# A change to a kernel

A Trainium2 kernel in raw Bass. Each change is traced through the code before it is run; then its result is given, and at the end why.

## The inputs

From the reference program:

~~~python
D_MODEL = 1024
BATCH = 1
SEQ = 256
DEPTH = 4
CHUNK = 64
QBLOCK = 128
ROPE_THETA = 10000.0
EPS = 1e-6
N_MIXERS = 3
N_A = (DEPTH + 2) // 3
N_B = (DEPTH + 1) // 3
N_C = DEPTH // 3
A_WIDTH = D_MODEL
CONV_WIDTH = 3
B_HEADS = 16
B_HEAD_DIM = 64
B_WIDTH = B_HEADS * B_HEAD_DIM
IDX_HEADS = 8
IDX_DIM = 64
IDX_ROPE_DIM = 32
TOPK_MAX = 256
B_IN_COLS = 4 * B_WIDTH + IDX_HEADS * IDX_DIM + IDX_DIM + IDX_HEADS
C_HEADS = 16
C_Q_LORA = 384
C_KV_LORA = 256
C_NOPE = 64
C_ROPE = 32
C_V = 64
C_QK = C_NOPE + C_ROPE
C_WIDTH = C_HEADS * C_V
C_IN_COLS = C_Q_LORA + C_KV_LORA + C_ROPE + C_WIDTH
DEPTH_2 = 2
N_MIXERS_2 = 2
EXPAND = 2
D_INNER = EXPAND * D_MODEL
POOL_WINDOWS = (2, 4, 8, 16)
N_POOL_GROUPS = len(POOL_WINDOWS)
POOL_GROUP_DIM = D_INNER // N_POOL_GROUPS
SB_HEADS = 16
SB_QK_DIM = 64
SB_V_DIM = D_INNER // SB_HEADS
SB_QK_WIDTH = SB_HEADS * SB_QK_DIM
Q_BLOCK = 128
RMS_EPS = 1e-6
N_POOL_LAYERS = (DEPTH_2 + 1) // 2
N_SB_LAYERS = DEPTH_2 // 2
def setup_inputs(seed=0):
    out = dict(first_inputs(seed))
    for name, value in second_inputs(seed + 1).items():
        if name != "x":
            out[name + "_2"] = value
    return out
def setup_inputs(seed=0):
    import zlib
    import numpy as np
    out = dict(_drawn_inputs(seed))
    spreads = {}
    factors = {'b_norm': 2.781,
     'b_q_norm': 8.0,
     'b_k_norm': 8.0,
     'c_norm': 8.0,
     'c_q_lat_norm': 8.0,
     'c_kv_lat_norm': 8.0,
     'c_q_norm': 8.0,
     'c_k_norm': 8.0,
     'norm_g_2': 4.042,
     'pool_scale_2': 7.192,
     'norm_f_2': 2.712}
    for name, (base, spread) in spreads.items():
        noise = np.random.default_rng([zlib.crc32(name.encode()), seed]).standard_normal(out[name].shape)
        drawn = base * np.exp(spread * noise) if base else spread * noise
        out[name] = __import__('jax').numpy.asarray(drawn.astype(out[name].dtype))
    for name, factor in factors.items():
        out[name] = (out[name] * factor).astype(out[name].dtype)
    return out
~~~

## The kernel

This version passes the check below. Parts that the changes do not touch are left out, as marked.

~~~python
from contextlib import ExitStack
import numpy as np
import concourse.bass as bass
from concourse import mybir
F32 = mybir.dt.float32
F32R = mybir.dt.float32r
I32 = mybir.dt.int32
ACT = mybir.ActivationFunctionType
ALU = mybir.AluOpType
ds = bass.ds
P = 128
D = 1024
T = 256
NK = D // P
NT = T // P
# ... lines 16 to 21 left out
HEADS = 16
W384 = 384
# ... lines 24 to 26 left out
A0, B0, C0, A1, P0, S0, END = 0, 10, 22, 36, 46, 62, 78
# ... lines 28 to 32 left out
C_COLS = 703
def shape_constants():
# ... lines 35 to 38 left out
    for col, block, half, used in ((C_RB, 64, 32, 64), (C_RI, 64, 16, 32)):
# ... lines 40 to 56 left out
    count = np.stack([1.0 / np.minimum(np.arange(T) + 1, w) for w in (2, 4, 8, 16)]).astype(np.float32)
    head_sel = np.repeat(np.eye(HEADS), 64, 1).astype(np.float32)
    return c, chunk, stick, count.reshape(1, 4 * T), head_sel
class Chain:
    def __init__(self, eng, sem):
        self.eng, self.sem, self.n, self.reg, self.per = eng, sem, 0, None, 0
    def value(self):
        return self.n if self.reg is None else self.reg * self.per + self.n
    def link(self, ins):
        self.n += 1
        ins.then_inc(self.sem, 1)
        self.eng.wait_ge(self.sem, self.value())
# ... lines 69 to 74 left out
def build(nc, a, out):
    ctx = ExitStack()
    with ctx:
# ... lines 78 to 80 left out
        def put(name, shape, dt=F32):
            n = int(np.prod(shape[1:])) * 4
            offset = base[0]
            base[0] = (offset + n + 31) // 32 * 32
            return at(name, shape, dt, offset)
# ... lines 86 to 90 left out
        xh, xl = put("xh", [P, NK, T], F32R), put("xl", [P, NK, T], F32R)
        yh_at = base[0]
        yh, yl = put("yh", [P, NK, T], F32R), put("yl", [P, NK, T], F32R)
# ... lines 94 to 96 left out
        arena = put("arena", [P, 48, T])
        tile_bytes = 4 * T
        y2h = at("y2h", [P, NK, T], F32R, arena_at)
        y2l = at("y2l", [P, NK, T], F32R, arena_at + 8 * tile_bytes)
# ... lines 101 to 104 left out
        xrow = at("xrow", [P, NT, D], F32, arena_at)
        grow = at("grow", [P, 2, P], F32, arena_at + 22 * tile_bytes)
        vB = at("vB", [P, NT, 1024], F32, arena_at + 16 * tile_bytes)
        vC = at("vC", [P, NT, 1024], F32, arena_at + 32 * tile_bytes)
        vS = at("vS", [P, NT, 2048], F32, arena_at + 16 * tile_bytes)
# ... lines 110 to 113 left out
        count = at("count", [P, 4 * T], F32, arena_at + 43 * tile_bytes)
        cst = put("cst", [P, C_COLS])
        ident, ones, tri = (cst[:, c:c + P] for c in (C_ID, C_ONE, C_TRI))
# ... lines 117 to 120 left out
        pick = put("pick", [P, W384])
        r = put("r", [P, T])
        r2 = put("r2", [P, T])
# ... lines 124 to 130 stand in the diff
        assert base[0] <= 229344, base[0]
        acc = ctx.enter_context(nc.psum_tensor("acc", [P, 4, 512], F32))
        aux = ctx.enter_context(nc.psum_tensor("aux", [P, 4, 512], F32))
        sems = {}
        def sem(name):
            if name not in sems:
                sems[name] = ctx.enter_context(nc.semaphore(name))
            return sems[name]
        landed = [sem("landed0"), sem("landed1")]
        hi_ready, lo_ready = sem("hi_ready"), sem("lo_ready")
        unit_done = sem("unit_done")
# ... lines 142 to 147 stand in the diff
        for u in range(C0 + 4, C0 + 8):
            shapes[u] = (3, 384)
# ... lines 150 to 153 left out
        for first in (A0 + 8, B0 + 10, C0 + 12, A1 + 8):
            shapes[first] = shapes[first + 1] = (4, 1024)
        for first in (P0 + 12, S0 + 12):
            for u in range(first, first + 4):
                shapes[u] = (4, 1024)
        def unit_shape(u):
            return shapes.get(u, (8, 512))
# ... lines 161 to 166 stand in the diff
        def _(sp):
            def load(u, pieces):
                if u >= 2:
                    free_slot(sp, u)
                for dst, src in pieces:
                    sp.dma_start(dst, src).then_inc(landed[u % 2], 16)
# ... lines 173 to 176 left out
            def plain(u, w, k0, c0):
                k, c = unit_shape(u)
                if k % 4 == 0:
                    cuts = [(i * k // 4, k // 4, 0, c) for i in range(4)]
                else:
                    cuts = [(0, k, i * c // 4, c // 4) for i in range(4)]
                load(u, [(slot(u, k, c)[:, ka:ka + kn, ca:ca + cn], rows(w, k0 + ka, kn, c0 + ca, cn))
                         for ka, kn, ca, cn in cuts])
            def conv_layer(u0, j):
                src = a["a_w_in"][j].rearrange("(k p) (s c) -> s p k c", p=P, s=4)
                def step(b, f, guard):
                    dst = slot(b, 8, 512)
                    if guard is not None:
                        sp.wait_ge(lo_ready, guard)
# ... lines 191 to 196 left out
                else:
                    for b in range(2):
                        step(b, b, 2 * (u0 + b) - 2)
                with sp.Fori(1, 4) as i:
                    for b in range(2):
# ... lines 202 to 207 stand in the diff
            u, dst = B0 + 1, slot(B0 + 1, 8, 136)
            load(u, [(dst[:, :, 0:64], rows(w, 0, 8, 4608, 64)), (dst[:, :, 64:128], rows(w, 0, 8, 4608, 64)),
                     (dst[:, 0:4, 128:136], rows(w, 0, 4, 4672, 8)), (dst[:, 4:8, 128:136], rows(w, 4, 4, 4672, 8))])
# ... lines 211 to 226 left out
            for g in range(4):
                plain(P0 + 3 * g, a["pool_w_in_2"][0], 0, 512 * g)
                plain(P0 + 3 * g + 1, a["pool_w_in_2"][0], 0, 2048 + 512 * g)
# ... lines 230 to 237 stand in the diff
                sp.wait_ge(sem("row_ready"), 2 * t + 2)
                sp.dma_start(out[0, t * P:(t + 1) * P, :], yrow[:, t, :]).then_inc(sem("stored"), 16)
            sp.wait_ge(sem("stored"), 16 * NT)
        @block.scalar
# ... lines 242 to 250 stand in the diff
            act.dma_start(head_sel[:, :], a["head_sel"]).then_inc(sem("sel_in"), 16)
            act.wait_ge(sem("grow_clear"), 1)
# ... lines 253 to 270 left out
            def split(u, part=(0, 1)):
                cut, end = half_cut(u)
                if 0 in part:
                    act.wait_ge(landed[u % 2], 64 * (u // 2 + 1))
                    if u >= 2:
                        act.wait_ge(unit_done, u - 1)
                    split_half(u % 2, 0, cut)
                if 1 in part:
                    split_half(u % 2, cut, end)
# ... lines 280 to 296 left out
            def conv_layer(u0, m):
# ... lines 298 to 308 left out
                y0 = y_count[0]
# ... lines 310 to 333 left out
            def head_root(count, buf):
                act.wait_ge(sem("hms_ready"), count)
                A(buf, buf, ACT.Sqrt).then_inc(sem("hsd_ready"), 1)
            squares(sqy[:, 0:4, :], arena[:, 0:4, :], 1)
            split(B0 + 4)
            for h in range(8):
# ... lines 340 to 342 left out
                A(relu[h % 2][:, :], aux[:, 1 + h % 2, 0:W384], ACT.Relu).then_inc(sem("idx_relu"), 1)
# ... lines 344 to 346 left out
            squares(sqy[:, 0:4, :], arena[:, 8:12, :], 3)
            head_root(1, work[0:16, 4, 0:T])
# ... lines 349 to 363 stand in the diff
                A(arena[:, t:t + n, :], arena[:, t:t + n, :], ACT.Silu).then_inc(sem("z_ready"), 1)
            silu(24, 4, 1)
            split(B0 + 10)
            silu(28, 4, 2)
            split(B0 + 11)
# ... lines 369 to 391 stand in the diff
            split(C0)
# ... lines 393 to 397 left out
            for n in range(5):
                act.wait_ge(sem("lat_raw"), n // 2 + 1)
                A(arena[:, 8 + n, :], arena[:, n, :], ACT.Square).then_inc(sem("lat_sq"), 1)
# ... lines 401 to 403 left out
            A(arena[:, 5:7, :], arena[:, 5:7, :], ACT.Sqrt).then_inc(sem("lsd_ready"), 1)
# ... lines 405 to 423 left out
                  ACT.Copy).then_inc(sem("v_ready"), 1)
# ... lines 425 to 441 left out
            for g in range(4):
# ... lines 443 to 447 left out
                A(ph[:, :, :], pad[2][:, :, 16:16 + T], ACT.Copy).then_inc(sem("ph_ready"), 1)
                act.wait_ge(sem("z_raw"), 4 + g + 1)
                A(arena[:, 39:43, :], arena[:, 39:43, :], ACT.Silu).then_inc(sem("z_ready"), 1)
                split(u + 3)
                y_count[0] += 1
                dst = (yh if g < 2 else y2h)[:, 4 * (g % 2):4 * (g % 2) + 4, :]
# ... lines 454 to 459 left out
            split(S0 + 1)
            root(5)
            split(S0 + 2)
# ... lines 463 to 476 stand in the diff
                    me.link(A(l, z, ACT.Abs))
                    me.link(A(l, l, ACT.Exp, scale=-1.0))
                    A(l, l, ACT.Ln, bias=1.0).then_inc(sem("ln_ready"), 1)
                if 1 <= i <= HEADS:
                    h = i - 1
                    act.wait_ge(sem("expo_ready"), h + 1)
# ... lines 483 to 490 stand in the diff
            split(S0 + 15)
# ... lines 492 to 494 left out
            for t in range(NT):
                for c in range(2):
                    act.wait_ge(sem("out_psum"), 2 * t + c + 1)
                    A(yrow[:, t, 512 * c:512 * c + 512], acc[:, 2 * t + c, :], ACT.Copy,
                      scale=rT[:, 4 + t:5 + t]).then_inc(sem("row_ready"), 1)
        @block.vector
        def _(dve):
            me = Chain(dve, sem("dve_chain"))
            V = nc.vector
            TT, TS, STT = V.tensor_tensor, V.tensor_scalar, V.scalar_tensor_tensor
            def split_half(b, lo, hi):
                TT(wlo[b][:, lo:hi], raw[b][:, lo:hi], whi[b][:, lo:hi].bitcast(F32), ALU.subtract)\
                    .then_inc(lo_ready, 1)
            def split(u):
                cut, end = half_cut(u)
                dve.wait_ge(hi_ready, 2 * u + 1)
                split_half(u % 2, 0, cut)
                dve.wait_ge(hi_ready, 2 * u + 2)
                split_half(u % 2, cut, end)
# ... lines 514 to 522 stand in the diff
                        V.tensor_copy(dst, src).then_inc(sem("x_ready"), 1)
                    else:
                        TT(dst, src, dst, ALU.add).then_inc(sem("x_ready"), 1)
# ... lines 526 to 536 left out
            def factor(m, square=False, spread=True):
                dve.wait_ge(sem("ssq_done"), m + 1)
                TS(rT[:, 0:2], aux[:, 0, 0:2], 1.0 / D, EPS, ALU.mult, ALU.add).then_inc(sem("ms_ready"), 1)
# ... lines 540 to 546 left out
                me.link(V.tensor_copy(r[:, :], aux[:, 1, 0:T]))
                if square:
                    TT(r2[:, :], r[:, :], r[:, :], ALU.mult).then_inc(sem("r2_ready"), 1)
# ... lines 550 to 559 stand in the diff
                        ins = STT(dst, src, scale, rb, ALU.mult, ALU.mult)
                ins.then_inc(sem(name), 1)
# ... lines 562 to 567 left out
            def conv_layer(u0, j2, k):
# ... lines 569 to 572 left out
                def step(b, j, u):
                    dve.wait_ge(unit_done, u + 1)
# ... lines 575 to 640 left out
            for h in range(8):
                dve.wait_ge(sem("idx_relu"), h + 1)
                for t, (lo, hi) in enumerate(((0, P), (P, W384))):
                    w, src = wi[:, t, h:h + 1], relu[h % 2]
# ... lines 645 to 703 left out
            def gate(t, z0, bank, n):
                dve.wait_ge(sem("pv_done"), n)
                if gate_n[0]:
                    dve.wait_ge(sem("yl_ready"), gate_n[0])
                TT(ytmp[:, :], acc[:, bank, 0:T], arena[:, z0 + t, :], ALU.mult).then_inc(sem("y_ready"), 1)
                gate_n[0] += 1
# ... lines 710 to 721 stand in the diff
                        ins.then_inc(sem("logits"), 1)
# ... lines 723 to 732 stand in the diff
            renorm(2, G_C)
            split(C0 + 1)
            factor(2)
            dve.wait_ge(unit_done, C0 + 1)
            for c in range(2):
                TT(arena[:, 2 * c:2 * c + 2, :], two(acc[:, c, :]), rb, ALU.mult).then_inc(sem("lat_raw"), 1)
            split(C0 + 2)
            dve.wait_ge(unit_done, C0 + 2)
# ... lines 741 to 744 left out
            TS(arena[K4, 39, :], arena[K4, 38, :], G[K4, G_CK:G_CK + 1], None, ALU.mult).then_inc(sem("krg"), 1)
# ... lines 746 to 804 left out
            for g in range(4):
# ... lines 806 to 816 left out
                    dve.wait_ge(sem("yl_ready"), 32 + g)
                    dve.wait_ge(sem("pl_ready"), g)
                src = 0
                for n in range(g + 1):
                    w, lo = 2 ** n, 2 ** (n + 1) - 1
                    dst = 1 + n % 2
                    me.link(TT(pad[dst][:, :, lo:16 + T], pad[src][:, :, lo:16 + T],
                               pad[src][:, :, lo - w:16 + T - w], ALU.add))
                    src = dst
# ... lines 826 to 832 left out
                ins.then_inc(sem("z_raw"), 1)
                split(u + 3)
                dve.wait_ge(unit_done, u + 3)
                dve.wait_ge(sem("z_ready"), 4 + g + 1)
# ... lines 837 to 845 left out
            split(S0)
            renorm(5, G_N2 + 8)
            split(S0 + 1)
# ... lines 849 to 867 stand in the diff
                        dve.wait_ge(sem("a_ready"), i - 1)
                    TT(work[:, i % 2, :], aux[:, i % 2, 0:W384], mask[:, :], ALU.add).then_inc(sem("zs_ready"), 1)
                if 1 <= i <= HEADS:
                    h = i - 1
                    dve.wait_ge(sem("ln_ready"), h + 1)
                    l = work[:, 2 + h % 2, :]
                    STT(l, work[:, h % 2, :], 0.0, l, ALU.max, ALU.add).then_inc(sem("sp_ready"), 1)
# ... lines 875 to 883 stand in the diff
            split(S0 + 14)
            split(S0 + 15)
# ... lines 886 to 892 left out
        def _(pool):
            TT = nc.gpsimd.tensor_tensor
            me = Chain(pool, sem("pool_chain"))
            nc.gpsimd.memset(grow[:, :, :], 1.0).then_inc(sem("grow_clear"), 1)
            yl_n = [0]
            def y_low(dst, src, high):
                yl_n[0] += 1
                pool.wait_ge(sem("yh_ready"), yl_n[0])
                TT(dst, src, high.bitcast(F32), ALU.subtract).then_inc(sem("yl_ready"), 1)
            def conv_layer(k):
# ... lines 903 to 908 left out
                y0 = yl_n[0]
# ... lines 910 to 917 left out
                        .then_inc(sem("yl_ready"), 1)
# ... lines 919 to 921 left out
            def rope(tile, cos, rows, raw_sem, count):
                n = rope_n[0]
                pool.wait_ge(sem(raw_sem), count)
# ... lines 925 to 928 left out
                TT(tile, ropeA[rows, n % 2, :], work[rows, 2 + n % 2, 0:T], ALU.add).then_inc(sem("rope_done"), 1)
                rope_n[0] += 1
            ALL, K4, Q4 = slice(0, P), slice(64, 96), slice(0, 96)
            pool.wait_ge(sem("table_ready"), 4)
            for n in range(5):
# ... lines 934 to 960 stand in the diff
                ins = nc.gpsimd.memset(pad[i][:, :, 0:16], 0.0)
            ins.then_inc(sem("pad_clear"), 1)
            mid = slice(16, 16 + T)
            for g in range(4):
# ... lines 965 to 967 left out
                hi, lo = (yh, yl) if g < 2 else (y2h, y2l)
                y_low(lo[:, rows, :], pad[1][:, :, mid], hi[:, rows, :])
            pool.dma_start(mask[:, :], a["stick_mask"]).then_inc(sem("stick_in"), 16)
            for h in range(HEADS):
                hi, lo = (yh, yl) if h < 8 else (xh, xl)
# ... lines 973 to 975 left out
        def _(pe):
            def mm(out_, lhsT, rhs, start, stop=False):
                return nc.tensor.matmul(out_, lhsT, rhs, start=start, stop=stop, skip_group_check=True)
            def three(out_, wh, wl, h, l, start):
                mm(out_, wh, h, start)
                mm(out_, wh, l, False)
                return mm(out_, wl, h, False)
# ... lines 983 to 992 stand in the diff
                        pe.wait_ge(lo_ready, 2 * u + 2)
                    if before:
# ... lines 995 to 1002 stand in the diff
            def x_wait(m, extra=None):
                def before(k):
                    pe.wait_ge(sem("xl_ready"), 8 * m + k + 1)
                    if k == 6:
                        square_sums(m)
# ... lines 1008 to 1016 left out
            def spread(m):
                pe.wait_ge(sem("rt_ready"), m + 1)
                for t in range(NT):
                    ins = mm(aux[:, 1, t * P:t * P + P], rT[:, 4 + t:5 + t].broadcast_to([P, P]), ident, True)
# ... lines 1021 to 1026 stand in the diff
            nc.tensor.transpose(acc[:, 0, P:P + 18], grow[0:18, 1, :], ident[0:18, 0:18]).then_inc(sem("g_psum"), 1)
            pe.wait_ge(sem("x_in"), 32)
            for n in range(NK):
# ... lines 1030 to 1035 stand in the diff
                    if b == 0:
                        spread(m)
                whv, wlv = zip(*(w_view(b, 8, 512) for b in range(2)))
                with pe.Fori(1, 4) as i:
                    for b in range(2):
                        pe.wait_ge(sem("acc_free"), i * 2 + (8 * k + b - 1))
                        for kt in range(8):
                            if kt in (0, 4):
                                pe.wait_ge(lo_ready, i * 4 + (2 * (u0 + b) + 1 + kt // 4))
                            for n in range(4):
                                ins = three(acc_tile(b, n), whv[b][:, kt, P * n:P * n + P],
# ... lines 1047 to 1055 stand in the diff
            u = B0 + 1
            wh, wl = w_view(u, 8, 136)
            for k in range(8):
                if k in (0, 4):
                    pe.wait_ge(lo_ready, 2 * u + 1 + k // 4)
                three(acc_tile(1, 0), wh[:, k, 0:P], wl[:, k, 0:P], xh[:, k, :], xl[:, k, :], k == 0)
                for t in range(NT):
                    tok = slice(t * P, t * P + P)
                    ins = three(acc[:, 3, 8 * t:8 * t + 8], xh[:, k, tok], xl[:, k, tok], wh[:, k, 128:136],
                                wl[:, k, 128:136], k == 0 and t == 0)
            ins.then_inc(unit_done, 1)
            rot_n = [0]
            def rotate(tile, rot, rows, out_rows, wait, count):
# ... lines 1069 to 1075 left out
            def taken(name, count):
                pe.wait_ge(sem(name), count)
# ... lines 1078 to 1083 left out
            for h in range(8):
# ... lines 1085 to 1090 left out
                mm(o[:, P:W384], arena[rows, t, P:T], arena[rows, 36, :], True).then_inc(sem("idx_s"), 1)
            taken("qk_raw", 1)
            unit(B0 + 4, in_tiles(0), xh, xl)
            def head_sums(dst, tiles, count, sel, lo, start, step, last=True):
                pe.wait_ge(sem("qk_sq"), count)
# ... lines 1096 to 1099 left out
            head_sums(aux[0:16, 0, 0:T], [(sqy[:, t, :], ALL) for t in range(8)], 2, C_SEL2, 14, True, 2)\
                .then_inc(sem("ssq_heads"), 1)
# ... lines 1102 to 1117 stand in the diff
                .then_inc(sem("ssq_heads"), 1)
            bc_n = [0]
            def spread_heads(factors, h, heads, m):
# ... lines 1121 to 1124 left out
                mm(aux[0:m, 2, 0:T], sel, factors, True).then_inc(sem("bc_psum"), 1)
# ... lines 1126 to 1133 left out
            def b_group(t0, buf):
                rope_group([(2 * (t % 8), arena[:, t, :]) for t in range(t0, t0 + 4)], work[0:16, buf, 0:T], 2,
# ... lines 1136 to 1142 stand in the diff
            pe.wait_ge(sem("hr_ready"), 2)
            b_group(8, 5)
            taken("v_ready", 4)
            unit(B0 + 9, in_tiles(1), xh, xl)
# ... lines 1147 to 1170 stand in the diff
                            pe.wait_ge(sem("y_ready"), 8 + 8 * layer + t - 1)
                        o, PT = acc[rows, t % 2, :], work[:, 2 + h % 2, :]
                        mm(o[:, 0:T], v[:, 0, 64 * h:64 * h + 64], PT[:, 0:T], True)
                        mm(o[:, P:T], v[:, 1, 64 * h:64 * h + 64], PT[:, T:W384], False).then_inc(sem("pv_done"), 1)
            def pair(t0):
                return lambda h: arena[64 * (h % 2):64 * (h % 2) + 64, t0 + h // 2, :]
            pe.wait_ge(sem("picked"), 2)
# ... lines 1178 to 1186 stand in the diff
            taken("lat_raw", 2)
            unit(C0 + 2, in_tiles(0), xh, xl)
# ... lines 1189 to 1196 left out
            def lat_wait(k0):
                return lambda k: pe.wait_ge(sem("latl_ready"), k0 + k + 1)
# ... lines 1199 to 1217 left out
            def ukv(n):
                u = C0 + 8 + n
                wh, wl = w_view(u, 2, 512)
                for k in range(2):
# ... lines 1222 to 1227 left out
                    for t in range(NT):
                        tok = slice(t * P, t * P + P)
# ... lines 1230 to 1255 left out
            for t in range(HEADS):
# ... lines 1257 to 1259 left out
                sel = ident[0:16, t:t + 1].broadcast_to([16, 96])
                mm(aux[0:96, 2 + t % 2, 0:T], sel, work[0:16, 4, 0:T], True).then_inc(sem("bc_psum"), 1)
            pe.wait_ge(sem("rope_done"), 38)
# ... lines 1263 to 1271 stand in the diff
                if g:
                    pe.wait_ge(sem("z_raw"), 4 + g)
                unit(u, in_tiles(u % 2), xh, xl, x_wait(4) if g == 0 else None)
# ... lines 1275 to 1277 left out
                    pe.wait_ge(sem("y_ready"), 32 + g)
                unit(u + 1, in_tiles((u + 1) % 2), xh, xl)
# ... lines 1280 to 1289 stand in the diff
            taken("sb_raw", 1)
# ... lines 1291 to 1309 stand in the diff
                    if i >= 2:
                        pe.wait_ge(sem("zs_ready"), i - 1)
# ... lines 1312 to 1317 stand in the diff
                    if h >= 2:
                        pe.wait_ge(sem("expo_ready"), h - 1)
                    o, sp = aux[:, 2 + h % 2, :], work[:, 2 + h % 2, :]
                    mm(o[:, 0:T], tri, sp[:, 0:T], True)
                    mm(o[:, P:T], ones, sp[:, T:W384], False)
                    mm(o[:, T:W384], tri, sp[:, T:W384], False).then_inc(sem("c_psum"), 1)
# ... lines 1324 to 1338 stand in the diff
                for c in range(2):
                    for n in range(4 * c, 4 * c + 4):
# ... lines 1341 to 1365 left out
~~~

## The check

Each version is built for the chip and then run in the instruction-level simulator with its race detector on. The run must end, and the outputs must be finite and agree with the reference within bounds. A version can fail by a data race, a semaphore race, a deadlock, NaN or inf, wrong values, a read of memory that it has not written, or a refusal by the build. The simulator fills memory that was never written with NaN and refuses most reads of bytes that still belong to an earlier tile.

## Change 1, to the kernel above

~~~diff
--- before.py
+++ after.py
@@ -124,7 +124,7 @@
         rT = put("rT", [P, 8])
         wi = put("wi", [P, NT, 8])
         top8 = put("top8", [P, 8])
-        stat = put("stat", [P, 2, 4])
+        stat = put("stat", [P, 3, 4])
         work = put("work", [P, 6, W384])
         ytmp = put("ytmp", [P, T])
         ropeA = work[:, 0:2, 0:T]
@@ -142,6 +142,8 @@
         block = ctx.enter_context(nc.Block())
         def acc_tile(s, n):
             return acc[:, 2 * s + n // 2, (n % 2) * T:(n % 2) * T + T]
+        def logit_buf(h):
+            return work[:, (0, 1, 4)[h % 3], :], stat[:, h % 3, :]
         def aux_tile(n):
             return aux[:, n // 2, (n % 2) * T:(n % 2) * T + T]
         shapes = {B0 + 1: (8, 136), C0 + 1: (8, 160)}
@@ -161,6 +163,8 @@
         def half_cut(u):
             k, c = unit_shape(u)
             return (k + 1) // 2 * c, k * c
+        FILL = [(0, 0, 8), (1, 0, 8)] + [(f, 4 * half, 4) for f in range(2, 6) for half in range(2)]
+        FILLED = (1, 2, 4, 6, 8, 10)
         def free_slot(eng, u):
             eng.wait_ge(lo_ready, 2 * u - 2)
         @block.sync
@@ -202,6 +206,9 @@
                         step(b, i * 2 + b, i * 4 + 2 * (u0 + b) - 2)
                 for h in range(2):
                     plain(u0 + 8 + h, a["a_w_out"][j], 4 * h, 0)
+            sp.dma_start(cst[:, :], a["constants"]).then_inc(sem("cst_in"), 16)
+            for t in range(NT):
+                sp.dma_start(xrow[:, t, :], a["x"][0, t * P:(t + 1) * P, :]).then_inc(sem("x_in"), 16)
             conv_layer(A0, 0)
             w = a["b_w_in"][0]
             plain(B0, w, 0, 4096)
@@ -230,8 +237,8 @@
                 plain(P0 + 3 * g + 2, a["pool_w_2"][0, g], 0, 0)
             for h in range(4):
                 plain(P0 + 12 + h, a["pool_w_out_2"][0], 4 * h, 0)
-            for n in range(12):
-                plain(S0 + n, a["sb_w_in_2"][0], 0, 512 * n)
+            for n, c in enumerate((0, 2, 1, 3, 4, 8, 5, 9, 6, 10, 7, 11)):
+                plain(S0 + n, a["sb_w_in_2"][0], 0, 512 * c)
             for h in range(4):
                 plain(S0 + 12 + h, a["sb_w_out_2"][0], 4 * h, 0)
             for t in range(NT):
@@ -242,9 +249,6 @@
         def _(act):
             me = Chain(act, sem("act_chain"))
             A = nc.scalar.activation
-            act.dma_start(cst[:, :], a["constants"]).then_inc(sem("cst_in"), 16)
-            for t in range(NT):
-                act.dma_start(xrow[:, t, :], a["x"][0, t * P:(t + 1) * P, :]).then_inc(sem("x_in"), 16)
             act.dma_start(table[:, 3, :].bitcast(I32), a["positions"].broadcast_to([P, T]))\
                 .then_inc(sem("pos_in"), 16)
             act.dma_start(mask[:, :], a["chunk_mask"]).then_inc(sem("mask_in"), 16)
@@ -349,15 +353,15 @@
             split(B0 + 6)
             squares(sqy[:, 4:8, :], arena[:, 12:16, :], 4)
             split(B0 + 7)
-            def values(v, u, n, count):
+            def values(v, u, n, s):
                 act.wait_ge(unit_done, u + 1)
                 for t in range(NT):
-                    A(v[:, t, 512 * n:512 * n + 512], acc[:, 2 * (u % 2) + t, :], ACT.Copy,
+                    A(v[:, t, 512 * n:512 * n + 512], acc[:, 2 * s + t, :], ACT.Copy,
                       scale=rT[:, 4 + t:5 + t]).then_inc(sem("v_ready"), 1)
             values(vB, B0 + 6, 0, 0)
             split(B0 + 8)
             head_root(2, work[0:16, 5, 0:T])
-            values(vB, B0 + 7, 1, 0)
+            values(vB, B0 + 7, 1, 1)
             split(B0 + 9)
             def silu(t, n, count):
                 act.wait_ge(sem("z_raw"), count)
@@ -369,23 +373,23 @@
             def softmax_heads(layer):
                 nc.scalar.preload_act_table_set("natural_log_exp_and_others")
                 h0 = HEADS * layer
-                for i in range(HEADS + 3):
+                for i in range(HEADS + 5):
                     if i < HEADS:
-                        L, st = work[:, i % 2, :], stat[:, i % 2, :]
+                        L, st = logit_buf(i)
                         act.wait_ge(sem("logits"), h0 + i + 1)
                         A(L[:, 0:P], L[:, 0:P], ACT.Exp, bias=st[:, 0:1], scale=-1.0, accum_out=st[:, 2:3])\
                             .then_inc(sem("exp_ready"), 1)
                         A(L[:, P:W384], L[:, P:W384], ACT.Exp, bias=st[:, 1:2], scale=-1.0,
                           accum_out=st[:, 3:4]).then_inc(sem("exp_ready"), 1)
-                    if 1 <= i <= HEADS:
-                        h = i - 1
+                    if 2 <= i <= HEADS + 1:
+                        h = i - 2
                         act.wait_ge(sem("pt_psum"), h0 + h + 1)
                         if h >= 2:
                             act.wait_ge(sem("pv_done"), h0 + h - 1)
                         A(work[:, 2 + h % 2, :], aux[:, 2 + h % 2, 0:W384], ACT.Copy)\
                             .then_inc(sem("pt_ready"), 1)
-                    if i >= 4 and i % 2 == 0:
-                        t = (i - 4) // 2
+                    if i >= 6 and i % 2 == 0:
+                        t = (i - 6) // 2
                         y_high(y_count[0] + 1, yh[:, t, :], ytmp[:, :])
                         y_count[0] += 1
             softmax_heads(0)
@@ -463,14 +467,12 @@
             split(S0 + 3)
             split(S0 + 4)
             split(S0 + 5)
-            for n in range(4):
-                values(vS, S0 + 4 + n, n, 0)
-                split(S0 + 6 + n)
-            for n in range(4):
-                silu(32 + 4 * n, 4, 8 + n + 1)
-                split(S0 + 10 + n)
+            values(vS, S0 + 4, 0, 0)
+            split(S0 + 6)
+            silu(32, 4, 9)
+            split(S0 + 7)
             nc.scalar.preload_act_table_set("natural_log_exp_and_others")
-            for i in range(HEADS + 2):
+            for i in range(HEADS + 3):
                 if i < HEADS:
                     z, l = work[:, i % 2, :], work[:, 2 + i % 2, :]
                     act.wait_ge(sem("zs_ready"), i + 1)
@@ -483,8 +485,16 @@
                     if h >= 2:
                         act.wait_ge(sem("sb_pv"), h - 1)
                     A(work[:, 4 + h % 2, :], work[:, h % 2, :], ACT.Exp).then_inc(sem("a_ready"), 1)
-                if i >= 2:
-                    h = i - 2
+                if i in FILLED:
+                    f = FILLED.index(i)
+                    if f % 2 == 0:
+                        values(vS, S0 + 6 + f, f // 2 + 1, 1)
+                    else:
+                        silu(32 + 4 * (f // 2 + 1), 4, 9 + f // 2 + 1)
+                        nc.scalar.preload_act_table_set("natural_log_exp_and_others")
+                    split(S0 + 8 + f)
+                if i >= 3:
+                    h = i - 3
                     y_count[0] += 1
                     y_high(y_count[0], (yh if h < 8 else xh)[:, h % 8, :], ytmp[:, :])
             split(S0 + 14)
@@ -514,9 +524,12 @@
             def renorm(m, gain):
                 if m == 0:
                     dve.wait_ge(sem("x_psum"), 1)
-                else:
-                    dve.wait_ge(unit_done, (A0, B0, C0, A1, P0, S0, END)[m])
                 for c in range(4):
+                    if m:
+                        if c < 3:
+                            dve.wait_ge(sem("out_bank"), 3 * (m - 1) + c + 1)
+                        else:
+                            dve.wait_ge(unit_done, (A0, B0, C0, A1, P0, S0, END)[m])
                     dst = xT[:, 2 * c:2 * c + 2, :]
                     src = aux[:, c, :].rearrange("p (n t) -> p n t", n=2)
                     if m == 0:
@@ -550,10 +563,10 @@
             def two(ap):
                 return ap.rearrange("p (n t) -> p n t", n=2)
             rb = r[:, :].rearrange("p (n t) -> p n t", n=1).broadcast_to([P, 2, T])
-            def take(u, t, name, scale=None):
+            def take(u, t, name, scale=None, s=None):
                 dve.wait_ge(unit_done, u + 1)
                 for c in range(2):
-                    src, dst = two(acc[:, 2 * (u % 2) + c, :]), arena[:, t + 2 * c:t + 2 * c + 2, :]
+                    src, dst = two(acc[:, 2 * (u % 2 if s is None else s) + c, :]), arena[:, t + 2 * c:t + 2 * c + 2, :]
                     if scale is None:
                         ins = TT(dst, src, rb, ALU.mult)
                     else:
@@ -710,12 +723,12 @@
             gate_n = [8]
             def softmax_heads(layer, bias, scale, z0):
                 h0 = HEADS * layer
-                for i in range(HEADS + 3):
+                for i in range(HEADS + 4):
                     if i < HEADS:
-                        L, st, S = work[:, i % 2, :], stat[:, i % 2, :], aux[:, i % 2, :]
+                        (L, st), S = logit_buf(i), aux[:, i % 2, :]
                         dve.wait_ge(sem("s_psum"), h0 + i + 1)
-                        if i >= 2:
-                            dve.wait_ge(sem("pt_psum"), h0 + i - 1)
+                        if i >= 3:
+                            dve.wait_ge(sem("pt_psum"), h0 + i - 2)
                         for n, (lo, hi) in enumerate(((0, P), (P, W384))):
                             ins = V.tensor_tensor_reduce(L[:, lo:hi], S[:, lo:hi], bias[:, lo:hi], -scale, 3.0e38,
                                                          ALU.add, ALU.min, st[:, n:n + 1])
@@ -723,10 +736,13 @@
                     if 1 <= i <= HEADS:
                         h = i - 1
                         dve.wait_ge(sem("exp_ready"), 2 * (h0 + h) + 2)
-                        st = stat[:, h % 2, :]
-                        V.reciprocal(st[:, 2:4], st[:, 2:4]).then_inc(sem("rs_ready"), 1)
-                    if i >= 4 and i % 2 == 0:
-                        t = (i - 4) // 2
+                        L, st = logit_buf(h)
+                        me.link(V.reciprocal(st[:, 2:4], st[:, 2:4]))
+                        for n, (lo, hi) in enumerate(((0, P), (P, W384))):
+                            ins = TS(L[:, lo:hi], L[:, lo:hi], st[:, 2 + n:3 + n], None, ALU.mult)
+                        ins.then_inc(sem("p_ready"), 1)
+                    if i >= 5 and i % 2:
+                        t = (i - 5) // 2
                         gate(t, z0, t % 2, h0 + 2 * t + 2)
             softmax_heads(0, pick, 64 ** -0.5, 24)
             split(C0)
@@ -849,19 +865,17 @@
             factor(5)
             take(S0, 0, "sb_raw", 0.125)
             split(S0 + 2)
-            take(S0 + 1, 4, "sb_raw", 0.125)
+            take(S0 + 1, 8, "sb_raw")
             split(S0 + 3)
-            take(S0 + 2, 8, "sb_raw")
+            take(S0 + 2, 4, "sb_raw", 0.125)
             split(S0 + 4)
             take(S0 + 3, 12, "sb_raw")
             split(S0 + 5)
-            for n in range(4):
-                split(S0 + 6 + n)
-            for n in range(4):
-                take(S0 + 8 + n, 32 + 4 * n, "z_raw")
-                split(S0 + 10 + n)
+            split(S0 + 6)
+            take(S0 + 5, 32, "z_raw")
+            split(S0 + 7)
             dve.wait_ge(sem("stick_in"), 16)
-            for i in range(HEADS + 2):
+            for i in range(HEADS + 3):
                 if i < HEADS:
                     dve.wait_ge(sem("z_psum"), i + 1)
                     if i >= 2:
@@ -875,9 +889,15 @@
                     dve.wait_ge(sem("c_psum"), h + 1)
                     TT(work[:, h % 2, :], work[:, h % 2, :], aux[:, 2 + h % 2, 0:W384], ALU.subtract)\
                         .then_inc(sem("expo_ready"), 1)
-                if i >= 2:
-                    h = i - 2
+                if i in FILLED:
+                    f = FILLED.index(i)
+                    if f % 2:
+                        take(S0 + 6 + f, 32 + 4 * (f // 2 + 1), "z_raw", s=1)
+                    split(S0 + 8 + f)
+                if i >= 3:
+                    h = i - 3
                     dve.wait_ge(sem("sb_pv"), h + 1)
+                    dve.wait_ge(sem("z_ready"), 9 + h // 4)
                     dve.wait_ge(sem("yl_ready"), gate_n[0])
                     TT(ytmp[:, :], acc[:, h % 2, 0:T], arena[:, 32 + h, :], ALU.mult).then_inc(sem("y_ready"), 1)
                     gate_n[0] += 1
@@ -934,27 +954,17 @@
                 rope(arena[:, 32 + n, :], table[:, 2, :], ALL, "idx_raw", 1 if n < 4 else 2)
             for t in range(16):
                 rope(arena[:, t, :], table[:, 0, :], ALL, "normed", t + 1)
-            def softmax_heads(layer):
-                h0 = HEADS * layer
-                for i in range(HEADS + 3):
-                    if i < HEADS:
-                        L, st = work[:, i % 2, :], stat[:, i % 2, :]
-                        pool.wait_ge(sem("rs_ready"), h0 + i + 1)
-                        for n, (lo, hi) in enumerate(((0, P), (P, W384))):
-                            ins = nc.gpsimd.tensor_scalar(L[:, lo:hi], L[:, lo:hi], st[:, 2 + n:3 + n], 1.0,
-                                                          ALU.mult, ALU.mult)
-                        ins.then_inc(sem("p_ready"), 1)
-                    if i >= 4 and i % 2 == 0:
-                        t = (i - 4) // 2
-                        y_low(yl[:, t, :], ytmp[:, :], yh[:, t, :])
-            softmax_heads(0)
+            def attention_low():
+                for t in range(NK):
+                    y_low(yl[:, t, :], ytmp[:, :], yh[:, t, :])
+            attention_low()
             rope(arena[K4, 39, :], table[:, 2, :], K4, "krg", 1)
             pool.wait_ge(sem("rope_done"), 22)
             nc.gpsimd.tensor_copy(arena[K4, 16:32, :], arena[K4, 39:40, :].broadcast_to([32, 16, T]))\
                 .then_inc(sem("kr_spread"), 1)
             for t in range(HEADS):
                 rope(arena[K4, t, :], table[:, 2, :], K4, "normed", 16 + t + 1)
-            softmax_heads(1)
+            attention_low()
             conv_layer(1)
             pool.wait_ge(sem("x_ready"), 17)
             for i in range(3):
@@ -983,10 +993,11 @@
             def w_view(u, k, c):
                 return (whi[u % 2][:, 0:k * c].rearrange("p (k c) -> p k c", k=k),
                         wlo[u % 2][:, 0:k * c].rearrange("p (k c) -> p k c", k=k))
-            def unit(u, tiles, h, l, before=None, even=None, k0=0, done=True, first=True):
+            def unit(u, tiles, h, l, before=None, k0=0, first=True, part=None):
                 K, C = unit_shape(u)
                 wh, wl = w_view(u, K, C)
-                for k in range(K):
+                ka, kn = part or (0, K)
+                for k in range(ka, ka + kn):
                     if k == 0:
                         pe.wait_ge(lo_ready, 2 * u + 1)
                     if k == (K + 1) // 2:
@@ -995,8 +1006,8 @@
                         before(k)
                     for n, (o, c, m) in enumerate(tiles):
                         ins = three(o, wh[:, k, c:c + m], wl[:, k, c:c + m], h[:, k0 + k, :], l[:, k0 + k, :],
-                                    first and k == 0 and (n % 2 == 0 if even is None else even[n]))
-                if done:
+                                    first and k == 0 and n % 2 == 0)
+                if ka + kn == K:
                     ins.then_inc(unit_done, 1)
             def in_tiles(s):
                 return [(acc_tile(s, n), P * n, P) for n in range(4)]
@@ -1021,6 +1032,17 @@
                 ins.then_inc(sem("r_psum"), 1)
             def out_unit(u, k0, h, l, wait, first):
                 unit(u, [(aux_tile(n), P * n, P) for n in range(NK)], h, l, wait, k0=k0, first=first)
+            def last_out_unit(u, k0, h, l, before):
+                wh, wl = w_view(u, 4, 1024)
+                pe.wait_ge(lo_ready, 2 * u + 2)
+                before()
+                for n in range(NK):
+                    c = slice(P * n, P * n + P)
+                    for k in range(4):
+                        ins = three(aux_tile(n), wh[:, k, c], wl[:, k, c], h[:, k0 + k, :], l[:, k0 + k, :], False)
+                    if n % 2 and n < NK - 1:
+                        ins.then_inc(sem("out_bank"), 1)
+                ins.then_inc(unit_done, 1)
             pe.wait_ge(sem("cst_in"), 16)
             pe.wait_ge(sem("grow_in"), 16 * 17)
             nc.tensor.transpose(acc[:, 0, 0:P], grow[:, 0, :], ident)
@@ -1030,6 +1052,9 @@
                 for t in range(NT):
                     ins = nc.tensor.transpose(aux_tile(n)[:, t * P:t * P + P], xrow[:, t, n * P:n * P + P], ident)
             ins.then_inc(sem("x_psum"), 1)
+            def out_pair(u, y0):
+                out_unit(u, 0, yh, yl, lambda kt: pe.wait_ge(sem("yl_ready"), y0 + kt + 1), True)
+                last_out_unit(u + 1, 4, yh, yl, lambda: pe.wait_ge(sem("yl_ready"), y0 + 8))
             def conv_layer(u0, m, k, y0):
                 for b in range(2):
                     unit(u0 + b, in_tiles(b), xh, xl, x_wait(m) if b == 0 else None)
@@ -1047,9 +1072,7 @@
                                             wlv[b][:, kt, P * n:P * n + P], xh[:, kt, :], xl[:, kt, :],
                                             kt == 0 and n % 2 == 0)
                         ins.then_inc(unit_done, 1)
-                for h in range(2):
-                    out_unit(u0 + 8 + h, 4 * h, yh, yl,
-                             lambda kt, h=h: pe.wait_ge(sem("yl_ready"), y0 + 4 * h + kt + 1), h == 0)
+                out_pair(u0 + 8, y0)
             conv_layer(A0, 0, 0, 0)
             unit(B0, in_tiles(0), xh, xl, x_wait(1))
             spread(1)
@@ -1102,16 +1125,17 @@
             taken("qk_raw", 2)
             unit(B0 + 5, in_tiles(1), xh, xl)
             taken("qk_raw", 3)
-            def v_unit(u, n_free):
+            def v_unit(u, s, k0=0, kn=8):
                 wh, wl = w_view(u, 8, 512)
-                for k in range(8):
+                for k in range(k0, k0 + kn):
                     if k in (0, 4):
                         pe.wait_ge(lo_ready, 2 * u + 1 + k // 4)
                     for t in range(NT):
                         tok = slice(t * P, t * P + P)
-                        ins = three(acc[:, 2 * (u % 2) + t, :], xh[:, k, tok], xl[:, k, tok], wh[:, k, :],
+                        ins = three(acc[:, 2 * s + t, :], xh[:, k, tok], xl[:, k, tok], wh[:, k, :],
                                     wl[:, k, :], k == 0)
-                ins.then_inc(unit_done, 1)
+                if k0 + kn == 8:
+                    ins.then_inc(unit_done, 1)
             v_unit(B0 + 6, 0)
             pe.wait_ge(sem("hr_ready"), 1)
             head_sums(aux[0:16, 0, T:2 * T], [(sqy[:, t, :], ALL) for t in range(8)], 4, C_SEL2, 14, True, 2)\
@@ -1136,7 +1160,7 @@
                            rotB, ALL, P, t0)
             b_group(0, 4)
             taken("qk_raw", 4)
-            v_unit(B0 + 7, 0)
+            v_unit(B0 + 7, 1)
             b_group(4, 4)
             taken("v_ready", 2)
             unit(B0 + 8, in_tiles(0), xh, xl)
@@ -1147,24 +1171,24 @@
             b_group(12, 5)
             def softmax_heads(layer, q, k, v):
                 h0 = HEADS * layer
-                for i in range(HEADS + 2):
+                for i in range(HEADS + 3):
                     if i < HEADS:
                         if i >= 2:
                             pe.wait_ge(sem("logits"), h0 + i - 1)
                         o, qh, kh = aux[:, i % 2, :], q(i), k(i)
                         mm(o[:, 0:P], qh[:, 0:P], kh[:, 0:P], True)
                         mm(o[:, P:W384], qh[:, P:T], kh, True).then_inc(sem("s_psum"), 1)
-                    if 1 <= i <= HEADS:
-                        h = i - 1
+                    if 2 <= i <= HEADS + 1:
+                        h = i - 2
                         pe.wait_ge(sem("p_ready"), h0 + h + 1)
                         if h >= 2:
                             pe.wait_ge(sem("pt_ready"), h0 + h - 1)
                         for n in range(3):
                             ins = nc.tensor.transpose(aux[:, 2 + h % 2, n * P:n * P + P],
-                                                      work[:, h % 2, n * P:n * P + P], ident)
+                                                      logit_buf(h)[0][:, n * P:n * P + P], ident)
                         ins.then_inc(sem("pt_psum"), 1)
-                    if i >= 2:
-                        h = i - 2
+                    if i >= 3:
+                        h = i - 3
                         t, rows = h // 2, slice(64 * (h % 2), 64 * (h % 2) + 64)
                         pe.wait_ge(sem("pt_ready"), h0 + h + 1)
                         if h >= 4 and h % 2 == 0:
@@ -1178,9 +1202,7 @@
             pe.wait_ge(sem("rope_done"), 21)
             pe.wait_ge(sem("z_ready"), 2)
             softmax_heads(0, pair(0), pair(8), vB)
-            for h in range(2):
-                out_unit(B0 + 10 + h, 4 * h, yh, yl,
-                         lambda kt, h=h: pe.wait_ge(sem("yl_ready"), 8 + 4 * h + kt + 1), h == 0)
+            out_pair(B0 + 10, 8)
             unit(C0, in_tiles(0), xh, xl, x_wait(2))
             spread(2)
             unit(C0 + 1, [(acc_tile(1, 0), 0, P), (acc_tile(1, 1)[0:96], 64, 96)], xh, xl)
@@ -1263,9 +1285,7 @@
             pe.wait_ge(sem("normed"), 48)
             pe.wait_ge(sem("z_ready"), 4)
             softmax_heads(1, lambda h: arena[Q4, h, :], lambda h: arena[Q4, 16 + h, :], vC)
-            for h in range(2):
-                out_unit(C0 + 12 + h, 4 * h, yh, yl,
-                         lambda kt, h=h: pe.wait_ge(sem("yl_ready"), 16 + 4 * h + kt + 1), h == 0)
+            out_pair(C0 + 12, 16)
             conv_layer(A1, 3, 1, 24)
             for g in range(4):
                 u = P0 + 3 * g
@@ -1280,10 +1300,11 @@
                 pe.wait_ge(sem("xb_taken"), 2 * g + 2)
                 pe.wait_ge(sem("pl_ready"), g + 1)
                 unit(u + 2, in_tiles(u % 2), ph, pl)
-            for h in range(4):
+            for h in range(3):
                 src = (yh, yl) if h < 2 else (y2h, y2l)
                 out_unit(P0 + 12 + h, 4 * (h % 2), *src,
                          lambda kt, h=h: pe.wait_ge(sem("yl_ready"), 32 + h + 1), h == 0)
+            last_out_unit(P0 + 15, 4, y2h, y2l, lambda: pe.wait_ge(sem("yl_ready"), 36))
             unit(S0, in_tiles(0), xh, xl, x_wait(5))
             spread(5)
             unit(S0 + 1, in_tiles(1), xh, xl)
@@ -1291,19 +1312,10 @@
             unit(S0 + 2, in_tiles(0), xh, xl)
             taken("sb_raw", 2)
             unit(S0 + 3, in_tiles(1), xh, xl)
-            for n in range(4):
-                if n < 2:
-                    taken("sb_raw", 3 + n)
-                else:
-                    taken("v_ready", 8 + 2 * (n - 1))
-                v_unit(S0 + 4 + n, 0)
-            for n in range(4):
-                if n < 2:
-                    taken("v_ready", 8 + 2 * (n + 3))
-                else:
-                    taken("z_raw", 8 + n - 1)
-                unit(S0 + 8 + n, in_tiles(n % 2), xh, xl)
-            taken("z_ready", 12)
+            taken("sb_raw", 3)
+            v_unit(S0 + 4, 0)
+            taken("sb_raw", 4)
+            unit(S0 + 5, in_tiles(1), xh, xl)
             q, k = pair(0), pair(8)
             for i in range(HEADS + 2):
                 if i < HEADS:
@@ -1312,6 +1324,17 @@
                     o, qh, kh = aux[:, i % 2, :], q(i), k(i)
                     mm(o[:, 0:T], kh[:, 0:P], qh, True)
                     mm(o[:, T:W384], kh[:, P:T], qh[:, P:T], True).then_inc(sem("z_psum"), 1)
+                if i < len(FILL):
+                    f, k0, kn = FILL[i]
+                    if k0 == 0:
+                        if f % 2 == 0:
+                            taken("z_raw", 9 + f // 2)
+                        else:
+                            taken("v_ready", 10 + 2 * (f // 2 + 1))
+                    if f % 2 == 0:
+                        v_unit(S0 + 6 + f, 1, k0, kn)
+                    else:
+                        unit(S0 + 6 + f, in_tiles(1), xh, xl, part=(k0, kn))
                 if 1 <= i <= HEADS:
                     h = i - 1
                     pe.wait_ge(sem("sp_ready"), h + 1)
@@ -1324,15 +1347,17 @@
                 if i >= 2:
                     h = i - 2
                     pe.wait_ge(sem("a_ready"), h + 1)
+                    pe.wait_ge(sem("v_ready"), 8 + 2 * (h // 4 + 1))
                     if h >= 2:
                         pe.wait_ge(sem("y_ready"), 36 + h - 1)
                     o, w = acc[:, h % 2, :], work[:, 4 + h % 2, :]
                     mm(o[:, 0:T], vS[:, 0, P * h:P * h + P], w[:, 0:T], True)
                     mm(o[:, P:T], vS[:, 1, P * h:P * h + P], w[:, T:W384], False).then_inc(sem("sb_pv"), 1)
-            for h in range(4):
+            for h in range(3):
                 src = (yh, yl) if h < 2 else (xh, xl)
                 out_unit(S0 + 12 + h, 4 * (h % 2), *src,
                          lambda kt, h=h: pe.wait_ge(sem("yl_ready"), 36 + 4 * h + kt + 1), h == 0)
+            last_out_unit(S0 + 15, 4, xh, xl, lambda: pe.wait_ge(sem("yl_ready"), 52))
             square_sums(6)
             pe.wait_ge(sem("y_ready"), 52)
             for t in range(NT):
~~~

### Trace

1. Hunks in order:
- `stat` grows from [P,2,4] to [P,3,4]. `logit_buf(h)` names work slots 0, 1, 4 and stat rows h%3.
- `FILL` (10 entries) and `FILLED = (1, 2, 4, 6, 8, 10)` are new.
- SP now issues the `cst` and `xrow` loads; ACT drops them.
- The S0 weight columns are permuted.
- ACT: `values` takes a slot s. The softmax loop lengthens to 21 trips. The S0 value and silu work moves partly into the stick loop.
- DVE: `renorm` waits per bank on `out_bank`, `take` gains s, softmax normalises on DVE, and three of the four S0 z takes move into the stick loop.
- Pool: `softmax_heads` is replaced by `attention_low`.
- PE: `unit` gains `part`; `last_out_unit`, `out_pair` and a `v_unit` with k ranges are new; softmax is skewed by one trip; the fill units sit inside the stick loop.

2. Space: `stat` goes from 32 to 48 bytes, so at most 32 more after rounding. The base cannot be formed from the printed lines, and the growth is small.

3. SP loads. `cst_in` is still raised by 16 and `x_in` by 2 x 16, and PE waits `pe.wait_ge(sem("x_in"), 32)`, the full total. This matches the Trainium skill's DMA page, where only the full count means landed. No SP wait precedes these loads in the hunk.

4. Per-bank residual. `last_out_unit` raises `out_bank` after n = 1, 3, 5, three per layer. `renorm` waits 3(m-1)+c+1 for c < 3 and `unit_done` for c = 3. Bank c holds tiles 2c and 2c+1, so each raise comes after both tiles of its bank, and PE matmuls complete in program order. Loop order n then k with start False adds onto what the earlier out units opened. DVE reading bank 0 while PE writes bank 1 is a different bank. Closed.

5. Softmax buffers. Head i uses slot i%3, last used by head i-3. DVE waits `pt_psum` >= h0+i-2, which is the transpose of head i-3. For i=3 that is 1, for i=15 it is 13. Work slot 4 also held head factors in rows 0:16, read by PE before the scores; DVE reaches slot 4 only after `s_psum`, which PE raises later in its order. The scale factor read is ordered by `me.link(V.reciprocal(...))`, and `exp_ready` >= 2(h0+h)+2 orders ACT's writes. `p_ready` is now raised once per head by DVE alone, and Pool no longer raises it. Closed.

6. Does the softmax skew deadlock? PE trip i transposes head i-2, needing DVE trip i-1. DVE trip i needs the transpose of head i-3, from PE trip i-1. PV of even head h at PE trip h+3 needs gate h/2-2, at DVE trip h+1. Gate t at DVE trip 2t+5 needs PV of head 2t+1 at PE trip 2t+4, and the y_high of gate t-1 at ACT trip 2t+4. Every edge points to an earlier trip, or to an earlier place in the same trip. Ends: DVE i=19 gives t=7, ACT i=20 gives t=7, PE i=18 gives h=15. Closed.

7. S0 columns. Units S0..S0+3 are columns 0, 2, 1, 3, taken to arena 0, 8, 4, 12, with 0.125 on the q units only. S0+4 is v column 4 and S0+5 is z column 8; the fill units are 5, 9, 6, 10, 7, 11. `values(vS, S0+6+f, f//2+1, 1)` and `32+4*(f//2+1)` agree with these. Closed.

8. Counts at the stick loop. The old wait `taken("v_ready", 8 + 2 * (n - 1))` with n=2 shows a base of 8 for `v_ready`, so `values(vS, S0 + 4, 0, 0)` brings it to 10. `take(S0 + 5, 32, "z_raw")` brings `z_raw` to 9. The next two `v_ready` raises come only from ACT's filled block.

9. PE trip 0: scores 0, then FILL[0] = (0,0,8): `taken("z_raw", 9)` is met and v_unit S0+6 runs whole, its weights split before the loop. Nothing else follows for i=0.

10. PE trip 1: scores 1 raise `z_psum` to 2. Then FILL[1] = (1,0,8) has k0 == 0 and f odd, so PE waits `taken("v_ready", 10 + 2 * (f // 2 + 1))`, which is 12. Only after this, in the same trip, comes `if 1 <= i <= HEADS`, h=0: the wait on `sp_ready` 1 and the matmuls that raise `c_psum` to 1.

11. Who raises `v_ready` to 12? ACT at `FILLED.index(1)` = 0, in its trip 1: `values(vS, S0 + 6 + f, f // 2 + 1, 1)`. Where in ACT trip 1 does it stand? After `if 1 <= i <= HEADS: h = i - 1` with `act.wait_ge(sem("expo_ready"), h + 1)`, a wait for 1, and after the Exp. ACT's stream is in order, so `values` cannot pass that wait.

12. Who raises `expo_ready` to 1? DVE trip 1, h=0: after the STT that raises `sp_ready`, `dve.wait_ge(sem("c_psum"), h + 1)` waits for 1, and the subtract then raises `expo_ready`. DVE trip 0 has no such block, so nothing earlier supplies it.

13. The ring: PE holds `c_psum` 1 behind `v_ready` 12; ACT holds `v_ready` 12 behind `expo_ready` 1; DVE holds `expo_ready` 1 behind `c_psum` 1. Could another raise break it? The other printed `v_ready` raises are the vB and earlier values, already counted in the 8, and `values(vS, S0 + 4, 0, 0)`. `c_psum` is raised only in the PE block. No raise breaks it.

14. The same shape recurs. PE trip 2 waits `z_raw` 10, raised by DVE's filled block of trip 2, which stands after `c_psum` 2, and that comes from PE trip 2 after its fill. PE trip 4 waits `v_ready` 14, given by ACT trip 4 after `expo_ready` 4, again from PE trip 4. These confirm that the drain of a fill unit is placed one link too late for the PE trip that wants its banks.

15. Remaining places: PV waits `v_ready` 8+2(h//4+1) match vS columns 128h; the gate's `z_ready` 9+h//4 matches the silus of 32, 36, 40, 44. The DVE and ACT ranges of 19 trips reach h=15 at i=18. No earlier fault appears in the layers before S0.

16. Weighing: the ring of step 13 depends on no timing; it closes on every schedule at the second trip of the stick loop, after the earlier layers have run. The forecast is a hang with PE, ACT and DVE each waiting on the next.

Verdict before the run: it deadlocks (chance of passing: 3 in 100).

### Result

The version deadlocked.

~~~text
DeadlockException: Deadlock detected!
simulate(): machine quiescent with 23 timeline(s) still parked — deadlock:
  core 0 I-10136: parked on SemWait { wait: SyncWait { sync_type: semaphore, id: 135, ant_name: Some("v_ready"), wait_mode: sem_ge_imm, wait_value: Some(12), wait_reg: None }, receive_overhead_ns: 12 }
  core 0 I-1447: parked on SemWait { wait: SyncWait { sync_type: semaphore, id: 156, ant_name: Some("expo_ready"), wait_mode: sem_ge_imm, wait_value: Some(1), wait_reg: None }, receive_overhead_ns: 8 }
  core 0 I-3473: parked on SemWait { wait: SyncWait { sync_type: semaphore, id: 197, ant_name: Some("c_psum"), wait_mode: sem_ge_imm, wait_value: Some(1), wait_reg: None }, receive_overhead_ns: 7 }
  core 0 I-4060: parked on SemWait { wait: SyncWait { sync_type: semaphore, id: 124, ant_name: Some("yh_ready"), wait_mode: sem_ge_imm, wait_value: Some(37), wait_reg: None }, receive_overhead_ns: 35 }
[cut]
~~~

## Trying a fix

Step 13 found this ring; step 14 found its recurrence. The parked waits are PE's `v_ready` 12, ACT's `expo_ready` 1 and DVE's `c_psum` 1; Pool's `yh_ready` 37 is downstream. PE must raise `c_psum` before the fill's wait, so the whole fill block moves behind it.

~~~diff
--- before.py
+++ after.py
@@ -1325,4 +1325,13 @@
                     mm(o[:, 0:T], kh[:, 0:P], qh, True)
                     mm(o[:, T:W384], kh[:, P:T], qh[:, P:T], True).then_inc(sem("z_psum"), 1)
+                if 1 <= i <= HEADS:
+                    h = i - 1
+                    pe.wait_ge(sem("sp_ready"), h + 1)
+                    if h >= 2:
+                        pe.wait_ge(sem("expo_ready"), h - 1)
+                    o, sp = aux[:, 2 + h % 2, :], work[:, 2 + h % 2, :]
+                    mm(o[:, 0:T], tri, sp[:, 0:T], True)
+                    mm(o[:, P:T], ones, sp[:, T:W384], False)
+                    mm(o[:, T:W384], tri, sp[:, T:W384], False).then_inc(sem("c_psum"), 1)
                 if i < len(FILL):
                     f, k0, kn = FILL[i]
@@ -1336,13 +1345,4 @@
                     else:
                         unit(S0 + 6 + f, in_tiles(1), xh, xl, part=(k0, kn))
-                if 1 <= i <= HEADS:
-                    h = i - 1
-                    pe.wait_ge(sem("sp_ready"), h + 1)
-                    if h >= 2:
-                        pe.wait_ge(sem("expo_ready"), h - 1)
-                    o, sp = aux[:, 2 + h % 2, :], work[:, 2 + h % 2, :]
-                    mm(o[:, 0:T], tri, sp[:, 0:T], True)
-                    mm(o[:, P:T], ones, sp[:, T:W384], False)
-                    mm(o[:, T:W384], tri, sp[:, T:W384], False).then_inc(sem("c_psum"), 1)
                 if i >= 2:
                     h = i - 2
~~~

At trips 1, 2, 4, 6 and 8, `c_psum` now precedes the wait for the same trip's drain, and each drained unit ended in an earlier PE trip. Counts and bytes stay unchanged. The last fill ends at trip 9, before the PV at trip 10 that lets `y_high` overwrite `xh`. The main remaining risk is a later race or a left-out wait that the deadlock hid. Chance of passing: 88 in 100.

The patched version passed the check.

The run confirms that no wait, count or race stops the patched version in the simulator; it was not run on a chip. The patch cures the fault: PE now signals `c_psum` before it waits for a drain. Every fill stays inside the stick loop. Given up is the fill's place between the scores and the `sp_ready` wait, where it could overlap the ACT and DVE work for that wait; it now stands between the `c_psum` matmuls and the PV. The try's "must" is too strict: moving PE's raise is one way to break the ring. Drains placed on ACT and DVE before their own trip's `expo_ready` and `c_psum` waits would break this ring too, because each drained unit ends in an earlier PE trip.

## Why change 1 failed

A raise placed, on an in-order engine, behind a wait that depends on it never happens. The rule comes from the code's order and the message. Before the change, all the S0 value and z units, with their drains, ran ahead of the stick loop, so no drain stood behind a wait of that loop. A chip would hang too: the Trainium skill's debugging page lists unsatisfiable semaphore waits as a cause of hangs.

The trace in hindsight. The verdict before the run was right, and steps 10 to 13 decided it. Step 14's recurrences recount correctly: `z_raw` 9 + 1 = 10 in PE trip 2, and `v_ready` 10 + 4 = 14 in PE trip 4. The patched version keeps these waits but places them after the same trip's `c_psum` raise.

Step 2 rested on a base that left-out lines hide. Reaching the stick loop shows that the build accepted the space and that the earlier layers, step 6's softmax skew included, did not hang. Step 15's vS and gate checks were not fully exercised in the failing run; the patched version ran through them and passed.

To carry over. When units are interleaved into a software-pipelined loop over several in-order engines, check for each wait added before a trip's signal that the raise it needs does not stand, on the draining engine, behind a wait that depends on that same signal.
